# A change to a kernel

A Trainium2 kernel in Tile. Each change is traced through the code before it is run; then its result is given, and at the end why.

## The inputs

From the reference program:

~~~python
D_MODEL = 1024
BATCH = 1
SEQ = 512
DEPTH = 2
HEAD_DIM = 64
N_BRANCH = 4
BRANCH_WIDTH = D_MODEL // N_BRANCH
POOL_WINDOWS = (2, 4, 8, 16)
N_POOL_GROUPS = len(POOL_WINDOWS)
POOL_GROUP = BRANCH_WIDTH // N_POOL_GROUPS
CONV_K = 3
MOBA_HEADS = BRANCH_WIDTH // HEAD_DIM
MOBA_BLOCK = 256
MOBA_TOPK = 3
MOBA_Q_CHUNK = 64
FOX_HEADS = BRANCH_WIDTH // HEAD_DIM
FOX_Q_BLOCK = 128
D_FF = 4 * D_MODEL
ROPE_THETA = 500000.0
ROPE_DIM = HEAD_DIM // 4
ALPHA = (2 * DEPTH) ** 0.25
BETA = (8 * DEPTH) ** -0.25
LN_EPS = 1e-5
FORGET_BIAS_INIT = 2.0
IN_SPLIT_WIDTHS = (BRANCH_WIDTH,) * 10 + (FOX_HEADS, N_BRANCH * D_MODEL)
IN_WIDTH = 10 * BRANCH_WIDTH + FOX_HEADS + N_BRANCH * D_MODEL
FORGET_COL0 = 10 * BRANCH_WIDTH
kernel_name = "hybrid_parallel_pool_conv_moba_fox_block"
_drawn_inputs = setup_inputs
def setup_inputs(seed: int = 0) -> dict:
    key = jax.random.key(seed)
    ks = jax.random.split(key, 24)
    f32 = jnp.float32
    nrm = lambda k, shape, s: jax.random.normal(k, shape, f32) * s
    x = jax.random.normal(ks[0], (BATCH, SEQ, D_MODEL), f32)
    c = jax.random.normal(ks[1], (BATCH, D_MODEL), f32)
    offsets = jax.random.randint(ks[2], (BATCH, 1), 0, 1024, dtype=jnp.int32)
    positions = jnp.arange(SEQ, dtype=jnp.int32)[None, :] + offsets
    w_ada = nrm(ks[3], (DEPTH, D_MODEL, 6 * D_MODEL), D_MODEL ** -0.5)
    b_ada = nrm(ks[4], (DEPTH, 6 * D_MODEL), 0.01)
    w_in = nrm(ks[5], (DEPTH, D_MODEL, IN_WIDTH), D_MODEL ** -0.5)
    b_in_raw = nrm(ks[6], (DEPTH, IN_WIDTH), 0.01)
    forget_b = FORGET_BIAS_INIT + nrm(ks[7], (DEPTH, FOX_HEADS), 0.1)
    b_in = jnp.concatenate([b_in_raw[:, :FORGET_COL0], forget_b,
                            b_in_raw[:, FORGET_COL0 + FOX_HEADS:]], axis=-1)
    w_pool = nrm(ks[8], (DEPTH, N_POOL_GROUPS, POOL_GROUP, POOL_GROUP), POOL_GROUP ** -0.5)
    pool_scale = 1.0 + nrm(ks[9], (DEPTH, BRANCH_WIDTH), 0.02)
    conv_w = nrm(ks[10], (DEPTH, CONV_K, BRANCH_WIDTH), CONV_K ** -0.5)
    w_branch = nrm(ks[11], (DEPTH, N_BRANCH, BRANCH_WIDTH, D_MODEL), BRANCH_WIDTH ** -0.5)
    w_o = nrm(ks[12], (DEPTH, D_MODEL, D_MODEL), BETA * D_MODEL ** -0.5)
    ln1_g = 1.0 + nrm(ks[13], (DEPTH, D_MODEL), 0.02)
    ln1_b = nrm(ks[14], (DEPTH, D_MODEL), 0.02)
    w_up = nrm(ks[15], (DEPTH, D_MODEL, D_FF), D_MODEL ** -0.5)
    b_up = nrm(ks[16], (DEPTH, D_FF), 0.01)
    w_down = nrm(ks[17], (DEPTH, D_FF, D_MODEL), BETA * D_FF ** -0.5)
    ln2_g = 1.0 + nrm(ks[18], (DEPTH, D_MODEL), 0.02)
    ln2_b = nrm(ks[19], (DEPTH, D_MODEL), 0.02)
    return {"x": x, "c": c, "positions": positions, "w_ada": w_ada, "b_ada": b_ada,
            "w_in": w_in, "b_in": b_in, "w_pool": w_pool, "pool_scale": pool_scale,
            "conv_w": conv_w, "w_branch": w_branch, "w_o": w_o, "ln1_g": ln1_g, "ln1_b": ln1_b,
            "w_up": w_up, "b_up": b_up, "w_down": w_down, "ln2_g": ln2_g, "ln2_b": ln2_b}
def setup_inputs(seed=0):
    import zlib
    import numpy as np
    out = dict(_drawn_inputs(seed))
    spreads = {}
    factors = {'b_ada': 3.251, 'pool_scale': 22.263, 'b_up': 8.0}
    for name, (base, spread) in spreads.items():
        noise = np.random.default_rng([zlib.crc32(name.encode()), seed]).standard_normal(out[name].shape)
        drawn = base * np.exp(spread * noise) if base else spread * noise
        out[name] = __import__('jax').numpy.asarray(drawn.astype(out[name].dtype))
    for name, factor in factors.items():
        out[name] = (out[name] * factor).astype(out[name].dtype)
    return out
~~~

## The kernel

This version passes the check below. Parts that the changes do not touch are left out, as marked.

~~~python
from contextlib import ExitStack, nullcontext
import concourse.bass as bass
import concourse.tile as tile
from concourse import mybir
from concourse._compat import with_exitstack
F32 = mybir.dt.float32
F32R = mybir.dt.float32r
BF16 = mybir.dt.bfloat16
I32 = mybir.dt.int32
AF = mybir.ActivationFunctionType
ALU = mybir.AluOpType
AX = mybir.AxisListType
PSUM = bass.MemoryType.PSUM
P = 128
D = 1024
T = 512
NT = T // P
KD = D // P
DEPTH = 2
FF = 4096
ALPHA = (2 * DEPTH) ** 0.25
EPS = 1e-5
C_IDENT, C_ICNT, C_IW, C_INV, C_MASK, C_TRI = 0, 128, 160, 162, 163, 291
NCONST = 419
NKEPT = 163
UNITS = 25
RAW_BUFS = 2
WHL_BUFS = 4
WHB_BUFS = 2
AW_BUFS = 3
T2_BUFS = 5
T2_SLOT = 2304
W_SLOT = 2112
CP_PAD = 40
NH = 4
ATT_RATE = 1.25
ATT_RATE2 = 1.35
V_RATE = 0.75
SOON = 2
AHEAD = 200
AV_LATER = 1
ROT_FLUSH = 1
ADA_IN = 0.5
ADA_G0 = 0
ADA_GATES = 3.0
ADA_FOX = 2.4
ADA_UP = 2.2
MOD_ACT = 238
XN_ACT = 0b01
HELD_WHL = 0
IN_ORDER = 1
O_OUTER = 3
D_OUTER = 27
GROUPS = [(0, 1), (1, 1), (2, 2), (4, 2), (6, 1), (7, 1)]
START = [(t[0], int(t[1])) for t in (
    "x3 b0 p0 x0 x1 x2 L0 L1 L2 n3 A0 N3 m0 m1 B0 n2 N0 N1 c0 N2 A1 S0 t0 B1 W0 v0 S1 A2 W1 t1 v1 L3 L4 B2 M0 Q0 "
    "M1 W2 S2 A3 t2 v2 t3 B3 v3 Q1 t4 M2 W3 Q2 S3 L5 W4 M3 v4 Q3 t5 A4 B4 M4 v5 W5 S4 A5 W6 t6 Q4 M5 B5 Q5 W7 "
    "v6 S5 t7 v7 M6 R0 k0 Q6 M7 Q7").split()]
STOP = 0
PINNED = "VST"
@with_exitstack
def decoder_kernel(ctx, tc, x, c, positions, w_ada, b_ada, w_in, b_in, w_pool, pool_scale, conv_w,
                   w_branch, w_o, ln1_g, ln1_b, w_up, b_up, w_down, ln2_g, ln2_b, consts, out):
    nc = tc.nc
    G = nc.gpsimd
    pinned = set()
    class Engine:
        def __init__(self, letter, engine):
            self.letter, self.engine = letter, engine
        def __getattr__(self, name):
            f = getattr(self.engine, name)
            if self.letter not in pinned:
                return f
            def g(*args, **kwargs):
                return tc.keep_in_program_order(f(*args, **kwargs))
            return g
    V, S, TE = Engine("V", nc.vector), Engine("S", nc.scalar), Engine("T", nc.tensor)
    cp = ctx.enter_context(tc.tile_pool(name="cp", bufs=1))
    up = ctx.enter_context(tc.tile_pool(name="up", bufs=UNITS))
    wp = ctx.enter_context(tc.tile_pool(name="wp", bufs=1))
    tp = ctx.enter_context(tc.tile_pool(name="tp", bufs=T2_BUFS))
    sp = ctx.enter_context(tc.tile_pool(name="sp", bufs=6))
    cp.tile([P, CP_PAD], F32, name="pad")
    pp = ctx.enter_context(tc.tile_pool(name="pp", bufs=1, space=PSUM))
    cnt = [0]
    def nm(s):
        cnt[0] += 1
        return f"{s}_{cnt[0]}"
    def unit(shape=(P, 1024), dt=F32):
        return up.tile(list(shape), dt, tag="unit", name=nm("unit"))
    def t2(n=512, dt=F32):
        bytes_ = 2 if dt == BF16 else 4
        return tp.tile([P, T2_SLOT // bytes_], dt, tag="t2", name=nm("t2"))[:, 0:n]
    def small(n=1, tag="s1"):
        return sp.tile([P, n], F32, tag=tag, name=nm("s"))
    PB = {"mm": 3, "br": 1, "S": 2, "tr": 2}
    def bank(tag):
        return pp.tile([P, 512], F32, tag=tag, name=nm("ps_" + tag), bufs=PB[tag])
    def rd(ap):
        return ap.bitcast(F32)
    def split(hi, lo, src):
        S.copy(hi, src)
        V.tensor_tensor(lo, src, rd(hi), op=ALU.subtract)
    last_mm = [None]
    def mm3(ps, wh, wl, ah, al, first, last):
        TE.matmul(ps, wh, ah, start=first, stop=False)
        TE.matmul(ps, wh, al, start=False, stop=False)
        last_mm[0] = TE.matmul(ps, wl, ah, start=False, stop=last)
    def load(dst, src):
        ins = nc.sync.dma_start(dst, src)
        if ordered[0]:
            tc.keep_in_program_order(ins)
            ordered[1] = ins.ins.name
        else:
            tc.add_manual_dep(ins.ins, ordered[1], mybir.DependencyInfo(
                mybir.DependencyClass.NoSync, mybir.DependencyReason.DATA), reason="after the start")
        return ins
    ordered = [True, None]
    later = []
    def flush_stores():
        while later:
            G.dma_start(*later.pop(0))
    c8 = cp.tile([KD, P], F32, name="c8")
    cst = cp.tile([P, NKEPT], F32, name="cst")
    cst2 = t2()[:, 0:NCONST - NKEPT]
    S.dma_start(c8, c[0].rearrange("(r p) -> r p", p=P))
    S.dma_start(cst, consts[:, 0:NKEPT])
    aw0 = []
    for a in range(2):
        aw0.append(unit((P, 4, 2, P)))
        for q in range(2):
            S.dma_start(aw0[a][:, :, q],
                        w_ada[0, 512 * a:512 * a + 512, q * D:q * D + P].rearrange("(k p) m -> p k m", p=P))
    posi = t2(dt=I32)
    ident = cst[:, C_IDENT:C_IDENT + P]
    mhalf = cp.tile([P, 1], F32, name="mhalf")
    G.memset(mhalf, -0.5)
    uT = wp.tile([P, KD, 2, T], F32R, name="uT")
    HALF = [slice(0, 512), slice(512, 1024)]
    scol, ccol = cp.tile([P, KD], F32, name="scol"), cp.tile([P, KD], F32, name="ccol")
    ps = bank("tr")
    TE.transpose(ps[:, :KD], c8, ident[:KD, :KD])
    V.tensor_copy(ccol, ps[:, :KD])
    S.activation(scol, ccol, AF.Tanh, scale=0.5)
    V.tensor_scalar(scol, scol, 1.0, 0.5, op0=ALU.add, op1=ALU.mult)
    V.tensor_tensor(scol, scol, ccol, op=ALU.mult)
    def mean_rstd(xt, sums):
        nmean, rstd = small(), small()
        if len(sums) == 2:
            V.tensor_scalar(nmean, sums[0], sums[1], -1.0 / D, op0=ALU.add, op1=ALU.mult)
        else:
            V.tensor_scalar(nmean, sums[0], -1.0 / D, None, op0=ALU.mult)
        S.activation(t2(1024, BF16), xt, AF.Square, bias=nmean, accum_out=rstd)
        return nmean, rstd
    def finish_rstd(rstd):
        V.tensor_scalar(rstd, rstd, 1.0 / D, EPS, op0=ALU.mult, op1=ALU.add)
        G.tensor_tensor(rstd, rstd, mhalf, op=ALU.pow)
    def statistics(xt, by_act):
        if by_act:
            s0, mean, rstd = small(), small(), small()
            S.activation(t2(1024, BF16), xt, AF.Identity, scale=-1.0 / D, accum_out=s0)
            S.activation(t2(1024, BF16), xt, AF.Square, bias=s0, accum_out=rstd)
            V.tensor_scalar(mean, s0, -1.0, None, op0=ALU.mult)
            finish_rstd(rstd)
            return mean, rstd
        st, mv, rstd = small(12, "bn"), small(2, "mv"), small()
        for h in range(2):
            V.bn_stats(st[:, 6 * h:6 * h + 6], xt[:, HALF[h]])
        V.bn_aggr(mv, st.rearrange("p (a b) -> p a b", a=2))
        V.tensor_scalar(rstd, mv[:, 1:2], EPS, None, op0=ALU.add)
        G.tensor_tensor(rstd, rstd, mhalf, op=ALU.pow)
        return mv, rstd
    def normalize(xt, mv, rstd, by_act):
        if by_act:
            nb = small()
            V.tensor_scalar(nb, mv[:, 0:1], rstd, -1.0, op0=ALU.mult, op1=ALU.mult)
            S.activation(xt, xt, AF.Identity, bias=nb, scale=rstd)
        else:
            V.tensor_scalar(xt, xt, mv[:, 0:1], rstd, op0=ALU.subtract, op1=ALU.mult)
    maskb = cp.tile([P, T], BF16, name="maskb")
    tri = cp.tile([P, P], F32R, name="tri")
    ones32 = cp.tile([P, 2], F32, name="ones32")
    ones = cp.tile([P, P], F32R, name="ones")
    V.tensor_scalar(ones32, ident[:, 0:2], 0.0, 1.0, op0=ALU.mult, op1=ALU.add)
    def constants():
        V.tensor_scalar(ones, ident, 0.0, 1.0, op0=ALU.mult, op1=ALU.add)
        G.memset(maskb[:, 0:T - P], 0.0)
        V.tensor_copy(maskb[:, T - P:T], cst2[:, C_MASK - NKEPT:C_MASK - NKEPT + P])
        V.tensor_copy(tri, cst2[:, C_TRI - NKEPT:C_TRI - NKEPT + P])
    B_IN, B_GATE, B_UP, B_CONV, B_PS, B_ADA = 0, 20, 52, 84, 90, 92
    ADA_ROW = {0: B_ADA, 1: B_ADA + 8, 3: B_ADA + 16, 4: B_ADA + 24}
    cols, hgate, qbias, stage = [], [], [], []
    def bias_rows(l):
        st = unit()[:, 0:P]
        stage.append(st)
        def place(dst, src):
            if l:
                load(dst, src)
            else:
                G.dma_start(dst, src)
        def rows(dst, src, n):
            place(st[dst:dst + n, :], src.rearrange("(r p) -> r p", p=P))
        rows(B_ADA, b_ada[l, 0:2 * D], 16)
        rows(B_ADA + 16, b_ada[l, 3 * D:5 * D], 16)
        rows(B_IN, b_in[l, 0:2560], 20)
        rows(B_GATE, b_in[l, 2564:6660], 32)
        rows(B_UP, b_up[l], 32)
        place(st[B_CONV:B_CONV + 6, :], conv_w[l].rearrange("k (t p) -> (k t) p", p=P))
        rows(B_PS, pool_scale[l], 2)
    def bias_columns(l):
        st = stage[l]
        ps = bank("tr")
        n = B_ADA + 32
        TE.transpose(ps[:, :n], st[:n], ident[:n, :n])
        cl = cp.tile([P, n], F32, name=f"cols{l}")
        V.tensor_copy(cl, ps[:, :n])
        for ch in (1, 4):
            a = cl[:, ADA_ROW[ch]:ADA_ROW[ch] + KD]
            V.tensor_scalar(a, a, 1.0, None, op0=ALU.add)
        cols.append(cl)
        hg = cp.tile([P, 32], F32, name=f"hgate{l}")
        V.tensor_scalar(hg, cl[:, B_GATE:B_GATE + 32], 0.5, None, op0=ALU.mult)
        hgate.append(hg)
        qb = cp.tile([P, 18], F32, name=f"qb{l}")
        V.tensor_scalar(qb, cl[:, 0:18], 0.125, None, op0=ALU.mult)
        qbias.append(qb)
    dp = ctx.enter_context(tc.tile_pool(name="dp", bufs=1, space=bass.MemoryType.DRAM))
    xmid = dp.tile([2, T, D], F32, name="xmid")
    csd = dp.tile([P, 2, T], F32, name="csd")
    def angles():
        ang, kk = t2(), t2()
        V.tensor_copy(ang, posi)
        V.tensor_scalar(ang, ang, cst[:, C_INV:C_INV + 1], None, op0=ALU.mult)
        MAGIC = 12582912.0
        V.tensor_scalar(kk, ang, 0.15915494309189535, MAGIC, op0=ALU.mult, op1=ALU.add)
        V.tensor_scalar(kk, kk, MAGIC, None, op0=ALU.subtract)
        for part in (6.28125, 0.0019350051879882812, 3.0199159819812327e-07):
            V.scalar_tensor_tensor(ang, kk, -part, ang, op0=ALU.mult, op1=ALU.add)
        V.tensor_scalar(ang, ang, 3.1415925, -3.1415925, op0=ALU.min, op1=ALU.max)
        return ang, kk
    def rotary_tables(cossin, ang, kk):
        COS, SIN = cossin[:, 0], cossin[:, 1]
        S.activation(SIN, ang, AF.Sin)
        S.activation(kk, ang, AF.Sin, scale=0.5)
        V.tensor_tensor(kk, kk, kk, op=ALU.mult)
        V.tensor_scalar(COS, kk, -2.0, 1.0, op0=ALU.mult, op1=ALU.add)
        G.dma_start(csd, cossin)
    adac = [[None] * 6 for _ in range(DEPTH)]
    gate_row = [[None] * 6 for _ in range(DEPTH)]
    def ada_chunk(l, ch):
        acc = unit()
        gate = ch in (2, 5)
        if gate:
            G.memset(acc, 0.0)
            load(acc[0:1, :], b_ada[l:l + 1, ch * D:(ch + 1) * D])
        aws = []
        def load_next():
            h, k = divmod(len(aws), KD)
            aw = wp.tile([P, 512], F32, tag="aw", name=nm("aw"), bufs=AW_BUFS)
            c0 = ch * D + h * 512
            load(aw, w_ada[l, k * P:(k + 1) * P, c0:c0 + 512])
            aws.append(aw)
        for n in range(AW_BUFS):
            load_next()
        yield
        for n in range(2 * KD):
            h, k = divmod(n, KD)
            a = acc[:, h * 512:h * 512 + 512]
            if k == 0 and not gate:
                ins = V.tensor_scalar(a, aws[n], scol[:, 0:1], None, op0=ALU.mult)
            else:
                ins = V.scalar_tensor_tensor(a, aws[n], scol[:, k:k + 1], a, op0=ALU.mult, op1=ALU.add)
            if last_mm[0] is not None:
                tc.add_manual_dep(ins.ins, last_mm[0].ins.name, mybir.DependencyInfo(
                    mybir.DependencyClass.NoSync, mybir.DependencyReason.DATA), reason="behind the tile")
            if len(aws) < 2 * KD:
                load_next()
            yield
        hl = unit((P, 2, 512), F32R)
        up_, lo_ = slice(0, 64), slice(64, 128)
        for h in range(2):
            t = t2()[up_]
            S.copy(t, acc[lo_, HALF[h]])
            V.tensor_tensor(t, acc[up_, HALF[h]], t, op=ALU.add)
            S.copy(hl[up_, h], t)
            V.tensor_tensor(hl[lo_, h], t, rd(hl[up_, h]), op=ALU.subtract)
        yield
        if gate:
            row = unit()
            gate_row[l][ch] = row
        else:
            ac = cp.tile([P, KD], F32, name=f"ada{l}_{ch}")
            adac[l][ch] = ac
        def sums(h):
            ps = bank("br")
            TE.matmul(ps, ones, hl[:, h], start=True, stop=True)
            if gate:
                S.copy(row[:, HALF[h]], ps)
            else:
                d = t2().rearrange("p (t m) -> p t m", m=P)
                V.tensor_tensor(d, ps.rearrange("p (t m) -> p t m", m=P), ident.unsqueeze(1).broadcast_to([P, 4, P]),
                                op=ALU.mult)
                V.reduce_sum(ac[:, 4 * h:4 * h + 4], d, axis=AX.X)
                if h:
                    V.tensor_tensor(ac, ac, cols[l][:, ADA_ROW[ch]:ADA_ROW[ch] + KD], op=ALU.add)
        soon.append([0, lambda: sums(0)])
        soon.append([1, lambda: sums(1)])
    pending = []
    ada_debt = [0.0]
    def ada_step(rate=1):
        ada_debt[0] += rate
        while ada_debt[0] >= 1.0:
            ada_debt[0] -= 1.0
            while pending:
                try:
                    next(pending[0])
                    break
                except StopIteration:
                    pending.pop(0)
    def ada_flush():
        while pending:
            ada_step()
        soon_step(True)
    between = []
    soon = []
    def soon_step(all=False):
        for f in list(soon):
            f[0] -= 1
            if f[0] < 0 or all:
                soon.remove(f)
                f[1]()
    debt = [0.0]
    def between_step(rate):
        debt[0] += rate
        while debt[0] >= 1.0:
            debt[0] -= 1.0
            while between:
                try:
                    next(between[0])
                    break
                except StopIteration:
                    between.pop(0)
    def between_flush():
        while between:
            between_step(1)
    def inside(k, rate):
        if k % 4 == 0:
            ada_step(ada_rate[0] / 2)
        elif k % 4 == 2:
            between_step(rate / 2)
        elif k == 5:
            soon_step()
    def norm_tail(xt, gb, bb, ps):
        sums = [small(), small()]
        for h in range(2):
            cs = HALF[h]
            V.scalar_tensor_tensor(xt[:, cs], xt[:, cs], ALPHA, ps[h], op0=ALU.mult, op1=ALU.add,
                                   accum_out=sums[h])
        nmean, rstd = mean_rstd(xt, sums)
        t = unit()
        V.scalar_tensor_tensor(t, xt, nmean, gb, op0=ALU.add, op1=ALU.mult)
        finish_rstd(rstd)
        sums = [small(), small()]
        for h in range(2):
            cs = HALF[h]
            V.scalar_tensor_tensor(xt[:, cs], t[:, cs], rstd, bb[:, cs], op0=ALU.mult, op1=ALU.add,
                                   accum_out=sums[h])
        return sums
    def modulate(l, sc, sh, xt, sums, i):
        nmean, rstd = mean_rstd(xt, sums)
        finish_rstd(rstd)
        V.tensor_tensor(nmean, nmean, rstd, op=ALU.mult)
        xn = unit()
        for h in range(2):
            if XN_ACT >> h & 1:
                S.activation(xn[:, HALF[h]], xt[:, HALF[h]], AF.Identity, bias=nmean, scale=rstd)
            else:
                V.tensor_scalar(xn[:, HALF[h]], xt[:, HALF[h]], rstd, nmean, op0=ALU.mult, op1=ALU.add)
            ps = bank("tr")
            for j in range(4):
# ... lines 381 to 392 left out
    def slot(shape, dt, tag, bufs):
        n, size = 1, (W_SLOT if tag in ("raw", "whl") else 512)
        for d in shape:
            n *= d
        t = wp.tile([P, size], dt, tag=tag, name=nm(tag), bufs=bufs)[:, 0:n]
        if len(shape) == 2:
            return t.rearrange("p (a b) -> p a b", b=shape[1])
        return t.rearrange("p (a b c) -> p a b c", b=shape[1], c=shape[2])
    def load_raw(shape, parts, tag="raw"):
        raw = slot(shape, F32, tag, RAW_BUFS)
        for dst, src in parts:
            last_load[0] = load(dst(raw), src)
        return raw
    last_load = [None]
    def whl(shape):
        return slot(shape, F32R, "whl", WHL_BUFS)
    def kcols(w, c0, n):
        return w[:, c0:c0 + n].rearrange("(k p) m -> p k m", p=P)
    def col_weights(w, c0, n=256):
        raw = load_raw((KD, n), [(lambda r: r, kcols(w, c0, n))])
        for j in range(n // P):
            t = whl((2, KD, P))
            with tc.high_priority(AHEAD):
                split(t[:, 0], t[:, 1], raw[:, :, j * P:(j + 1) * P])
            yield t
    def project(w, tiles, evac, nh):
        heads = []
        for ci, c0 in enumerate(tiles):
            for j, t in enumerate(col_weights(w, c0)):
                idx = 2 * ci + j
                if idx < nh:
# ... lines 424 to 442 left out
    ada_rate = [0]
    def token_values(l, c0, n):
        w = w_in[l]
        raw = load_raw((KD, n), [(lambda r: r, kcols(w, c0, n))])
        th, tl = whl((KD, n)), whl((KD, n))
        split(th, tl, raw)
        v2 = [unit((P, 2, 2, 4, 64), F32R) for _ in range(2)]
        z = None
        if n > 256:
            z = small(16, "z")
            zb = small(4, "zb")
            load(zb, b_in[l:l + 1, c0 + 256:c0 + n].broadcast_to([P, n - 256]))
        for i in range(NT):
            ps = bank("mm")
            cs = slice(i * P, (i + 1) * P)
# ... lines 458 to 466 left out
    OWN = [slice(0, 64), slice(64, 128)]
    def stack_queries(src):
        q = unit((P, 2, T), F32R)
        for hh in range(2):
            own, other = OWN[hh], OWN[1 - hh]
            S.copy(q[own, hh], src[own])
            V.tensor_tensor(q[other, hh], src[own], rd(q[own, hh]), op=ALU.subtract)
        return q
# ... lines 475 to 490 left out
    def attention(qk, v2, second, ys, vbias, delay):
        def logits(pr, hh, pair):
# ... lines 493 to 502 left out
            for sps in banks:
                n = sps.shape[1]
                mxs.append(small())
                rows.append(t2()[:, :n])
                V.tensor_tensor_reduce(rows[-1], sps, maskb[:, T - n:T], -1.0, 3.0e38, ALU.add, ALU.min, mxs[-1])
            for mx, pr_ in zip(mxs, rows):
                sms.append(small())
                S.activation(pr_, pr_, AF.Exp, bias=mx, scale=-1.0, accum_out=sms[-1])
            for sm, pr_ in zip(sms, rows):
# ... lines 512 to 514 left out
        def transpose(pts, i, pr_):
            tps = bank("tr")
            for j in range(i + 1):
                TE.transpose(tps[:, j * P:(j + 1) * P], pr_[:, j * P:(j + 1) * P], ident)
            src = tps.rearrange("p (j q) -> p j q", q=P)
            n = min(i + 1, 2)
            qc = slice(i * P, (i + 1) * P)
            split(pts[0][:, 0:n, qc], pts[1][:, 0:n, qc], src[:, 0:n])
            if i > 1:
                qc = slice((i - 2) * P, (i - 1) * P)
                split(pts[2][:, 0, 0:i - 1, qc], pts[2][:, 1, 0:i - 1, qc], src[:, 2:i + 1])
        def values(pr, hh, pts):
            own, other = OWN[hh], OWN[1 - hh]
            av = bank("mm")
            for j in range(NT):
                w = v2[j // 2][:, j % 2, pr, 2 * hh:2 * hh + 2].rearrange("p b d -> p (b d)")
                for a in range(2):
                    p = pts[a][:, j, j * P:T] if j < 2 else pts[2][:, a, j - 2, (j - 2) * P:2 * P]
                    TE.matmul(av[:, j * P:T], w, p, start=j + a == 0, stop=j + a == NT)
            y = t2()
            S.copy(y[own], av[other])
            V.scalar_tensor_tensor(y[own], y[own], vbias[own, pr:pr + 1], av[own], op0=ALU.add, op1=ALU.add)
            split(ys[pr][own, 0], ys[pr][own, 1], y[own])
        todo = []
        def run():
            for f in list(todo):
                f[0] -= 1
                if f[0] < 0:
                    todo.remove(f)
                    f[1]()
        for _ in range(delay):
            yield
        for pr in range(2):
            ys[pr] = unit((P, 2, T), F32R)
            for hh in range(2):
                pts = [unit((P, 2, T), F32R) for _ in range(2)] + [unit((P, 2, 2, 2 * P), F32R)]
                for pair in ((0, 1), (2, 3)):
                    run()
                    rows = logits(pr, hh, pair)
                    for i, pr_ in rows:
                        todo.append([0, lambda pts=pts, i=i, pr_=pr_: transpose(pts, i, pr_)])
                    if pair[1] == NT - 1:
                        todo.append([AV_LATER, lambda pr=pr, hh=hh, pts=pts: values(pr, hh, pts)])
                    yield
# ... lines 559 to 562 left out
    def forget_rows(z, qk, second):
        mn, e, s, s2, acc = (small(16, "lf") for _ in range(5))
        V.tensor_scalar(mn, z, 0.0, None, op0=ALU.min)
        S.activation(e, z, AF.Abs)
        S.activation(e, e, AF.Exp, scale=-1.0)
        V.tensor_scalar(s, e, 2.0, None, op0=ALU.add)
        V.reciprocal(s, s)
        V.tensor_tensor(s, s, e, op=ALU.mult)
        V.tensor_tensor(s2, s, s, op=ALU.mult)
# ... lines 572 to 574 left out
        V.scalar_tensor_tensor(acc, acc, 1.0, s, op0=ALU.add, op1=ALU.mult)
        V.scalar_tensor_tensor(acc, acc, -2.0, mn, op0=ALU.mult, op1=ALU.add)
        before = small(16, "lf")
        G.memset(before[:, 0:4], 0.0)
        for i in range(1, NT):
            V.tensor_tensor(before[:, 4 * i:4 * i + 4], before[:, 4 * i - 4:4 * i], acc[:, 4 * i - 4:4 * i], op=ALU.add)
        parts = []
        for src in (acc, before):
            hl = [sp.tile([P, 16], F32R, tag="lh", name=nm("lh"), bufs=4) for _ in range(2)]
# ... lines 584 to 588 left out
        for a in range(4):
            TE.matmul(ps[:, 0:16], tri if a < 2 else ones, parts[a], start=a == 0, stop=a == 3)
        cum = small(16, "lf")
        V.tensor_copy(cum, ps[:, 0:16])
        ch = sp.tile([P, 16], F32R, tag="lh", name=nm("ch"), bufs=4)
        V.tensor_copy(ch, cum)
        c4 = cum.rearrange("p (i h) -> p i h", h=4)
        h4 = rd(ch).rearrange("p (i h) -> p i h", h=4)
        stg = unit((P, 2, NT, 4, 32))
        stq, stk = stg[:, 0], stg[:, 1]
        G.memset(stg, 0.0)
# ... lines 600 to 610 left out
        for a in range(2):
            ps = bank("tr")
            for i in range(NT):
                TE.transpose(ps[:, i * P:(i + 1) * P], stg[:, a, i].rearrange("p h c -> p (h c)"), ident)
            for pr in range(2):
                if a == 0:
                    second[pr] = unit((P, 2, T), F32R)
                for hh in range(2):
                    own, other = OWN[hh], OWN[1 - hh]
                    if a == 0:
                        V.tensor_copy(second[pr][own, hh], rd(qk[pr][own, hh]))
                        S.copy(second[pr][other, hh], ps[other])
                    else:
                        lo = qk[2 + pr][1]
                        r0 = other.start + 32 * pr
                        r1 = other.start + 32 * (1 - pr)
                        G.memset(rd(lo[r1:r1 + 32, hh]), 0.0)
                        S.copy(lo[r0:r0 + 32, hh], ps[r0:r0 + 32])
            yield
    def bcast(row):
        b = unit()
        load(b, row.broadcast_to([P, 1024]))
        return b
    def out_project(w, grow, nk, n_outer, act, finish, g_row, b_row, xsrc):
        accs = []
        for tags in (("tr", "tr"), ("S", "S"), ("mm", "mm"), ("mm", "br")):
            accs.append([bank(t) for t in tags])
        def block(k, i, ah, al, wh, wl, halves=(0, 1)):
            cs = slice(i * P, (i + 1) * P)
            for h in halves:
                ns = slice(h * 512, h * 512 + 512)
                mm3(accs[i][h], ah[:, cs], al[:, cs], wh[:, ns], wl[:, ns], k == 0, k == nk - 1)
        held = []
        raw = None
        rows = []
        for k in range(nk):
            if k % 2 == 0:
                raw = load_raw((2, 1024), [(lambda r: r, w[k * P:(k + 2) * P, :].rearrange("(a p) m -> p a m", p=P))])
            if k < n_outer + HELD_WHL:
                t = whl((2, 1024))
                wh, wl = t[:, 0], t[:, 1]
            else:
                wh, wl = unit(dt=F32R), unit(dt=F32R)
            V.tensor_tensor(raw[:, k % 2], raw[:, k % 2], grow, op=ALU.mult)
            split(wh, wl, raw[:, k % 2])
            ah, al = act(k)
            if k < n_outer:
                for i in range(NT):
                    block(k, i, ah, al, wh, wl)
            else:
                held.append((k, ah, al, wh, wl))
            if k == nk - 2:
                with tc.issue_after(last_load[0].ins):
                    rows += [bcast(g_row), bcast(b_row)]
                    xts = [unit() for _ in range(NT)]
                    for i in range(NT):
                        load(xts[i], xsrc[i * P:(i + 1) * P, :])
        for i in range(NT):
            with tc.issue_after(last_mm[0].ins) if i and IN_ORDER else nullcontext():
                if i < NT - 1:
                    for k, ah, al, wh, wl in held:
                        block(k, i, ah, al, wh, wl)
                else:
                    for h in range(2):
                        for k, ah, al, wh, wl in held:
                            block(k, i, ah, al, wh, wl, (h,))
            finish(i, xts[i], rows, accs[i])
    def first_projection(w, tiles, evac):
        n = 2 * len(tiles)
        banks = [bank(t) for t in ("mm", "mm", "mm", "br", "S", "S")[:n]]
        ada01 = cp.tile([P, 2, KD], F32, name="ada01")
        adac[0][0], adac[0][1] = ada01[:, 0], ada01[:, 1]
        wts = [None] * KD
        def load_ada(k0, g):
            kp = 4 // g
            aw = [unit((P, kp, 2, g * P)) for _ in range(2 * g)]
            for a, t in enumerate(aw):
                for q in range(2):
                    load(t[:, :, q], kcols(w_ada[0, kp * P * a:kp * P * (a + 1)], q * D + k0 * P, g * P))
            return aw
        def load_rows(k):
            raw = unit((P, n // 2, 256))
            a = 0
            while a < n // 2:
                b = a + 1
                while b < n // 2 and tiles[b] == tiles[b - 1] + 256:
                    b += 1
                load(raw[:, a:b].rearrange("p a m -> p (a m)"),
                     w[k * P:(k + 1) * P, tiles[a]:tiles[b - 1] + 256])
                a = b
            return raw
        def ada_first(k0, g, aw, both, part):
            kp = 4 // g
            for kk in range(4 * part, 4 * part + 4):
                src = aw[kk // kp][:, kk % kp].rearrange("p q m -> p (q m)")
                acc = both[:, kk % 2]
                if kk < 2:
                    V.tensor_scalar(acc, src, scol[:, kk:kk + 1], None, op0=ALU.mult)
                else:
                    V.scalar_tensor_tensor(acc, src, scol[:, kk:kk + 1], acc, op0=ALU.mult, op1=ALU.add)
            if part:
                V.tensor_tensor(both[:, 0], both[:, 0], both[:, 1], op=ALU.add)
        def ada_sums(k0, g, acc):
            ps = bank("tr")
            for m in range(2 * g):
                TE.matmul(ps[:, 2 * m:2 * m + 2], acc[:, m * P:(m + 1) * P], ones32, start=True, stop=True)
            V.tensor_tensor(ada01[:, :, k0:k0 + g],
                            ps[:, 0:4 * g].rearrange("p (q t a) -> p q t a", q=2, a=2)[:, :, :, 0],
                            cols[0][:, B_ADA:B_ADA + 16].rearrange("p (q k) -> p q k", q=2)[:, :, k0:k0 + g],
                            op=ALU.add)
        xT = [None] * KD
        def transpose(k):
            xT[k] = bank("tr")
            for i in range(NT):
                TE.transpose(xT[k][:, i * P:(i + 1) * P], xs[i][:, k * P:(k + 1) * P], ident)
        def prepare(k):
            ps = xT[k]
            v = t2()
            S.activation(v, ps, AF.Identity, bias=adac[0][0][:, k:k + 1], scale=adac[0][1][:, k:k + 1])
            split(uT[:, k, 0], uT[:, k, 1], v)
        def weights(k, raw):
            wts[k] = whl((2, n // 2, 256))
            split(wts[k][:, 0], wts[k][:, 1], raw)
        def products(k, part):
            for m in range(n // 2 * part, n // 2 * (part + 1)):
                ms = slice((m % 2) * P, (m % 2) * P + P)
                mm3(banks[m], wts[k][:, 0, m // 2, ms], wts[k][:, 1, m // 2, ms], uT[:, k, 0], uT[:, k, 1],
                    k == 0, k == KD - 1)
        raws, aws, accs = [None] * KD, [aw0], []
        def loads(gi):
            k0, g = GROUPS[gi]
            if gi:
                aws.append(load_ada(k0, g))
            for k in range(k0, k0 + g):
                raws[k] = load_rows(k)
        def first(gi, part):
            if not part:
                accs.append(unit((P, 2, 2 * GROUPS[gi][1] * P)))
            ada_first(*GROUPS[gi], aws[gi], accs[gi], part)
        def load_x(i):
            load(xs[i], x[0, i * P:(i + 1) * P, :])
        xs = [unit() for _ in range(NT)]
        stats = [None] * NT
        pinned.update(PINNED)
        for step in START:
            f, i = step
            if f == "x":
                load_x(i)
            elif f == "L":
                loads(i)
            elif f == "n":
                stats[i] = statistics(xs[i], False)
            elif f == "m":
                stats[i] = statistics(xs[i], True)
            elif f in "ND":
                normalize(xs[i], *stats[i], f == "N")
            elif f in "AB":
                first(i, f == "B")
            elif f == "S":
                ada_sums(*GROUPS[i], accs[i][:, 0])
            elif f == "b":
                bias_rows(0)
            elif f == "c":
                bias_columns(0)
            elif f == "p":
                G.dma_start(posi, positions.broadcast_to([P, T]))
                G.dma_start(cst2, consts[:, NKEPT:NCONST])
            elif f == "k":
                constants()
            elif f == "t":
                transpose(i)
            elif f == "v":
                prepare(i)
            elif f == "W":
                weights(i, raws[i])
            elif f in "MQ":
                products(i, f == "Q")
            elif f == "R":
                angs = angles()
        if STOP:
            return
        ordered[0] = False
        pinned.clear()
        for m in (0, 1, 2, 3, 4, 5):
            evac(m, banks[m])
        rotary_tables(cossin(), *angs)
    for l in range(DEPTH):
        pending += [ada_chunk(l, ch) for ch in (2, 3, 4)]
        qk = [None] * 4
        qf2 = [None] * 2
        def rotary_evac(idx, ps):
            scale = 0.125 if idx < 2 else 1.0
            b = (qbias[l] if idx < 2 else cols[l])[:, 8 + idx:9 + idx]
            if idx % 2 == 0:
                qf2[idx // 2] = unit((P, 2, T))
            S.activation(qf2[idx // 2][:, idx % 2], ps, AF.Identity, bias=b, scale=scale)
        SWAP = [p ^ 8 if p < 16 else p for p in range(32)]
        def rotate():
            COS, SIN = cs_[0][:, 0], cs_[0][:, 1]
            for idx in (0, 2, 1, 3):
                qf = qf2[idx // 2][:, idx % 2]
                a = t2()
                V.stream_shuffle(a, qf, SWAP)
                V.tensor_tensor(qf, qf, COS, op=ALU.mult)
                V.tensor_tensor(a, a, SIN, op=ALU.mult)
                V.tensor_tensor(qf, qf, a, op=ALU.add)
                if idx < 2:
                    qk[idx] = stack_queries(qf)
                else:
                    qk[idx] = stack_keys(qf)
                yield
        fqk = [None] * 4
        def fox_evac(idx, ps):
            if idx < 2:
                qf = t2()
                S.activation(qf, ps, AF.Identity, bias=qbias[l][:, 14 + idx:15 + idx], scale=0.125)
                fqk[idx] = stack_queries(qf)
            else:
                fqk[idx] = stack_keys(ps, cl[:, 14 + idx:15 + idx])
        def first_evac(idx, ps):
            if idx < 4:
                rotary_evac(idx, ps)
            else:
                fox_evac(idx - 4, ps)
        cs_ = []
        def cossin():
            cs_.append(unit((P, 2, T)))
            return cs_[0]
        if l:
            load(cossin(), csd)
        if l == 0:
            first_projection(w_in[l], [1024, 1280, 1792], first_evac)
            if STOP:
                return
            bias_rows(1)
            bias_columns(1)
        else:
            project(w_in[l], [1024, 1280, 1792], first_evac, NH)
        wpool = [unit((P, 2, P)), unit((P, 2, 2, P), F32R)]
        G.memset(wpool[0], 0.0)
        for g in range(4):
            hp = slice(64 * (g % 2), 64 * (g % 2) + 64)
            load(wpool[0][hp, g // 2, hp], w_pool[l, g])
        between.append(rotate())
        v2, _ = token_values(l, 1536, 256)
        if ROT_FLUSH:
            between_flush()
        split(wpool[1][:, 0], wpool[1][:, 1], wpool[0])
        y_moba, y_fox = [None, None], [None, None]
        between.append(attention(qk, v2, None, y_moba, cols[l][:, 12:14], 3))
        cl = cols[l]
        y_pool = [None, None]
        def pool_evac(idx, ps):
            pe = t2(528)
            G.memset(pe[:, 0:16], 0.0)
            pv = pe[:, 16:528]
            S.activation(pv, ps, AF.Identity, bias=cl[:, idx:idx + 1])
            cur, w = pe, 1
            sums = {}
            for lvl in range(4 if idx else 2):
                nxt = t2(528)
                if lvl < 3:
                    G.memset(nxt[:, 0:16], 0.0)
                V.tensor_tensor(nxt[:, 16:528], cur[:, 16:528], cur[:, 16 - w:528 - w], op=ALU.add)
                cur, w = nxt, 2 * w
                sums[w] = nxt
            pooled = t2()
            for g in range(2):
                hp = slice(64 * g, 64 * g + 64)
                s = sums[(2, 4, 8, 16)[2 * idx + g]]
                V.scalar_tensor_tensor(pooled[hp, :], s[hp, 16:528], cst[hp, C_IW + idx:C_IW + idx + 1],
                                       pe[hp, 16:528], op0=ALU.mult, op1=ALU.subtract)
                V.tensor_tensor(pooled[hp, 0:16], s[hp, 16:32],
                                cst[hp, C_ICNT + 16 * idx:C_ICNT + 16 * idx + 16], op=ALU.mult)
                V.tensor_tensor(pooled[hp, 0:16], pooled[hp, 0:16], pe[hp, 16:32], op=ALU.subtract)
            ph = unit((P, 2, T), F32R)
            split(ph[:, 0], ph[:, 1], pooled)
            def mix():
                yp = bank("br")
                mm3(yp, wpool[1][:, 0, idx], wpool[1][:, 1, idx], ph[:, 0], ph[:, 1], True, True)
                y = unit((P, 2, T), F32R)
                sc = cl[:, B_PS + idx:B_PS + idx + 1]
                S.activation(y[:, 0], yp, AF.Identity, scale=sc)
                V.scalar_tensor_tensor(y[:, 1], yp, sc, rd(y[:, 0]), op0=ALU.mult, op1=ALU.subtract)
                y_pool[idx] = y
            soon.append([SOON, mix])
        ada_rate[0] = ADA_IN
        ada_rate[0] = ADA_IN
        y_conv = [None, None]
        cc, zz = [None, None], [None, None]
        def conv_evac(idx, ps):
            kind, t = idx // 2, idx % 2
            if kind == 0:
                if t == 0:
                    cc2 = unit((P, 2, T))
                    cc[0], cc[1] = cc2[:, 0], cc2[:, 1]
                S.activation(cc[t], ps, AF.Identity, bias=cl[:, 4 + t:5 + t])
            elif kind == 1:
                v = t2(528)
                G.memset(v[:, 14:16], 0.0)
                V.scalar_tensor_tensor(v[:, 16:528], ps, cl[:, 6 + t:7 + t], cc[t], op0=ALU.add, op1=ALU.mult)
                z = t2()
                wc = [cl[:, B_CONV + 2 * j + t:B_CONV + 2 * j + t + 1] for j in range(3)]
# ... lines 914 to 923 left out
        def mixers_evac(idx, ps):
            if idx < 2:
                conv_evac(idx, ps)
            elif idx < 4:
                pool_evac(idx - 2, ps)
            else:
                conv_evac(idx - 2, ps)
# ... lines 931 to 934 left out
        def gates(n, ys):
            for dp in range(4):
# ... lines 937 to 939 left out
                for j in range(2):
# ... lines 941 to 944 left out
                    tb = wp.tile([P, 2, 2, P], F32R, tag="whb", name=nm("whb"), bufs=WHB_BUFS)
# ... lines 946 to 983 left out
        pending += [ada_chunk(l, 5)] + ([ada_chunk(l + 1, 0), ada_chunk(l + 1, 1)] if l + 1 < DEPTH else [])
        def finish1(i, xt, rows, ps):
            st = norm_tail(xt, *rows, ps)
            later.append((xmid[0, i * P:(i + 1) * P, :], xt))
            modulate(l, 4, 3, xt, st, i)
        out_project(w_o[l], gate_row[l][2], KD, O_OUTER, lambda k: (mhl[k][:, 0], mhl[k][:, 1]), finish1,
                    ln1_g[l:l + 1, :], ln1_b[l:l + 1, :], x[0] if l == 0 else xmid[1])
        hts = [unit((P, 2, T)) for _ in range(FF // P // 2)]
        def up_evac(idx, ps):
            r = t2()
            S.activation(r, ps, AF.Relu, bias=cl[:, B_UP + idx:B_UP + idx + 1])
            S.activation(hts[idx // 2][:, idx % 2], r, AF.Square)
# ... lines 996 to 998 left out
        def h_hl(k):
            t = unit((P, 2, T), F32R)
            split(t[:, 0], t[:, 1], hts[k // 2][:, k % 2])
            return t[:, 0], t[:, 1]
        def finish2(i, xt, rows, ps):
            last = l + 1 == DEPTH
            st = norm_tail(xt, *rows, ps)
            if last:
                for h in range(2):
                    nc.sync.dma_start(out[0, i * P:(i + 1) * P, HALF[h]], xt[:, HALF[h]])
            else:
                later.append((xmid[1][i * P:(i + 1) * P, :], xt))
                modulate(l + 1, 1, 0, xt, st, i)
        out_project(w_down[l], gate_row[l][5], FF // P, D_OUTER, h_hl, finish2,
                    ln2_g[l:l + 1, :], ln2_b[l:l + 1, :], xmid[0])
_INS = ["x", "c", "positions", "w_ada", "b_ada", "w_in", "b_in", "w_pool", "pool_scale", "conv_w",
# ... lines 1015 to 1033 left out
def kernel(**inputs):
# ... lines 1035 to 1039 left out
    for name in _INS:
        a = np.ascontiguousarray(inputs[name])
        arrays[f"in_{name}_dram"] = a
        args.append(nc.dram_tensor(f"in_{name}_dram", a.shape, mybir.dt.from_np(a.dtype), kind="ExternalInput").ap())
    cst = _constants()
    arrays["in_consts_dram"] = cst
    args.append(nc.dram_tensor("in_consts_dram", cst.shape, F32, kind="ExternalInput").ap())
    args.append(nc.dram_tensor("out_0_dram", (1, T, D), F32, kind="ExternalOutput").ap())
# ... lines 1048 to 1052 left out
~~~

## The check

Each version is built for the chip and then run in the instruction-level simulator with its race detector on. The run must end, and the outputs must be finite and agree with the reference within bounds. A version can fail by a data race, a semaphore race, a deadlock, NaN or inf, wrong values, a read of memory that it has not written, or a refusal by the build. The simulator fills memory that was never written with NaN and refuses most reads of bytes that still belong to an earlier tile. Tile gives a tile its slot at its first write; tiles of one tag take their slots in the order in which the code first writes them, while other ready work may be reordered; a deadlock over slots is found when the kernel is built.

## Change 1, to the kernel above

~~~diff
--- before.py
+++ after.py
@@ -53,7 +53,7 @@
 D_OUTER = 27
 GROUPS = [(0, 1), (1, 1), (2, 2), (4, 2), (6, 1), (7, 1)]
 START = [(t[0], int(t[1])) for t in (
-    "x3 b0 p0 x0 x1 x2 L0 L1 L2 n3 A0 N3 m0 m1 B0 n2 N0 N1 c0 N2 A1 S0 t0 B1 W0 v0 S1 A2 W1 t1 v1 L3 L4 B2 M0 Q0 "
+    "b0 p0 x2 L0 L1 L2 n3 A0 B0 e3 m0 e0 n2 m1 e1 N3 N0 N1 e2 c0 N2 A1 S0 t0 B1 W0 v0 S1 A2 W1 t1 v1 L3 L4 B2 M0 Q0 "
     "M1 W2 S2 A3 t2 v2 t3 B3 v3 Q1 t4 M2 W3 Q2 S3 L5 W4 M3 v4 Q3 t5 A4 B4 M4 v5 W5 S4 A5 W6 t6 Q4 M5 B5 Q5 W7 "
     "v6 S5 t7 v7 M6 R0 k0 Q6 M7 Q7").split()]
 STOP = 0
@@ -125,12 +125,15 @@
     cst2 = t2()[:, 0:NCONST - NKEPT]
     S.dma_start(c8, c[0].rearrange("(r p) -> r p", p=P))
     S.dma_start(cst, consts[:, 0:NKEPT])
-    aw0 = []
+    aw0, xs = [], [unit() for _ in range(NT)]
     for a in range(2):
         aw0.append(unit((P, 4, 2, P)))
         for q in range(2):
-            S.dma_start(aw0[a][:, :, q],
-                        w_ada[0, 512 * a:512 * a + 512, q * D:q * D + P].rearrange("(k p) m -> p k m", p=P))
+            tc.keep_in_program_order(nc.sync.dma_start(
+                aw0[a][:, :, q],
+                w_ada[0, 512 * a:512 * a + 512, q * D:q * D + P].rearrange("(k p) m -> p k m", p=P)))
+    for i in (3, 0, 1):
+        S.dma_start(xs[i], x[0, i * P:(i + 1) * P, :])
     posi = t2(dt=I32)
     ident = cst[:, C_IDENT:C_IDENT + P]
     mhalf = cp.tile([P, 1], F32, name="mhalf")
@@ -157,23 +160,25 @@
         G.tensor_tensor(rstd, rstd, mhalf, op=ALU.pow)
     def statistics(xt, by_act):
         if by_act:
-            s0, mean, rstd = small(), small(), small()
+            s0, mean, rstd = small(), small(1, "mean"), small(1, "rs")
             S.activation(t2(1024, BF16), xt, AF.Identity, scale=-1.0 / D, accum_out=s0)
             S.activation(t2(1024, BF16), xt, AF.Square, bias=s0, accum_out=rstd)
             V.tensor_scalar(mean, s0, -1.0, None, op0=ALU.mult)
             finish_rstd(rstd)
             return mean, rstd
-        st, mv, rstd = small(12, "bn"), small(2, "mv"), small()
+        st, mv, rstd = small(12, "bn"), small(2, "mv"), small(1, "rs")
         for h in range(2):
             V.bn_stats(st[:, 6 * h:6 * h + 6], xt[:, HALF[h]])
         V.bn_aggr(mv, st.rearrange("p (a b) -> p a b", a=2))
         V.tensor_scalar(rstd, mv[:, 1:2], EPS, None, op0=ALU.add)
         G.tensor_tensor(rstd, rstd, mhalf, op=ALU.pow)
         return mv, rstd
-    def normalize(xt, mv, rstd, by_act):
+    def negated_mean(mv, rstd):
+        nb = small(1, "nb")
+        V.tensor_scalar(nb, mv[:, 0:1], rstd, -1.0, op0=ALU.mult, op1=ALU.mult)
+        return nb
+    def normalize(xt, mv, rstd, nb, by_act):
         if by_act:
-            nb = small()
-            V.tensor_scalar(nb, mv[:, 0:1], rstd, -1.0, op0=ALU.mult, op1=ALU.mult)
             S.activation(xt, xt, AF.Identity, bias=nb, scale=rstd)
         else:
             V.tensor_scalar(xt, xt, mv[:, 0:1], rstd, op0=ALU.subtract, op1=ALU.mult)
@@ -749,7 +754,6 @@
             ada_first(*GROUPS[gi], aws[gi], accs[gi], part)
         def load_x(i):
             load(xs[i], x[0, i * P:(i + 1) * P, :])
-        xs = [unit() for _ in range(NT)]
         stats = [None] * NT
         pinned.update(PINNED)
         for step in START:
@@ -775,6 +779,8 @@
             elif f == "p":
                 G.dma_start(posi, positions.broadcast_to([P, T]))
                 G.dma_start(cst2, consts[:, NKEPT:NCONST])
+            elif f == "e":
+                stats[i] = stats[i] + (negated_mean(*stats[i]),)
             elif f == "k":
                 constants()
             elif f == "t":
~~~

### Trace

1. Hunks in order.
 - `START`: `x3`, `x0` and `x1` are dropped, `x2` stays after `b0 p0`, `B0` comes earlier, steps `e3 e0 e1 e2` are added, `N3` comes later, and `n2` now stands before `m1`. From `c0 N2 A1` on the string is unchanged.
 - Head: `xs` is created beside `aw0` (tag "unit"). The four `aw0` loads move from the Activation queue to SP with `keep_in_program_order`. `xs[3]`, `xs[0]` and `xs[1]` are loaded through `S.dma_start`.
 - `statistics`: `mean` moves to tag "mean" and `rstd` to tag "rs", both in pool `sp`, bufs 6.
 - `negated_mean` is new (tag "nb"), and `normalize` takes `nb`.
 - `first_projection` loses its local `xs`, and the step loop gains branch `e`.

2. Names. Is every moved name defined before use? `unit`, `up`, `NT`, `Engine` and `S` all stand above the new lines, and `x` is the kernel argument. The loop `for i in (3, 0, 1)` leaves `i` bound in the outer function, but `load_x(i)`, `transpose(k)` and the step loop bind their own. In `first_projection`, `xs[i]` now resolves by closure to the outer list, since the local assignment is gone. `HALF` is not used by the moved lines.

3. Are all four x tiles written before their first read? `for i in (3, 0, 1)` covers 3, 0, 1, and `x2` calls `load(xs[2], ...)`. Readers by step: n3 reads xs[3], m0 xs[0], n2 xs[2], m1 xs[1]. Each follows its write in code order, so Tile records the read after write and makes a completion wait. The sources are `x[0, i*P:(i+1)*P, :]`, [128,1024] fp32, the size of the unit tile. DMAs on different queues do not complete in issue order, but no read here relies on that.

4. `aw0` on SP. The destination `aw0[a][:, :, q]` and the source expression are the same as before, with no cast or transpose, so a hardware-queue DMA is legal from SP. `load` passes the same kind of object to `tc.keep_in_program_order`. The reader is `ada_first` at A0 and B0. For kk 0..3 it reads aw[0] and for kk 4..7 aw[1] (kp=4), so both tiles are covered.

5. Tuple arithmetic. `statistics` returns `(mean, rstd)` or `(mv, rstd)`, a 2-tuple. At e3, `stats[3] + (negated_mean(*stats[3]),)` gives three entries. N3 then calls `normalize(xs[3], mv, rstd, nb, True)`, which is five arguments for five parameters.
 - Order: n3 … e3 … N3; m0 e0 … N0; m1 e1 … N1; n2 … e2 … N2.
 - No N runs on a 2-tuple and no e runs twice. START has no D.
 - `stats` starts as None entries, and each e comes after its n or m.
 That closes on the string itself.

6. Operands of `negated_mean`: `V.tensor_scalar(nb, mv[:, 0:1], rstd, -1.0, op0=mult, op1=mult)` is the instruction that stood in `normalize`. All operands are SBUF fp32 over 128 partitions. For the m path, `mv` is `mean`, width 1, so `[:, 0:1]` is within bounds. It gives -mean·rstd, and Identity with scale `rstd` and bias `nb` gives (x-mean)·rstd. The value is unchanged.

7. Does V need a result that stands behind it?
 - V is pinned: n3 (stats, +EPS), A0, B0, e3, m0 (negate, 1/D), e0, n2, m1, e1, e2, then c0's copies.
 - e3 waits for G's pow after n3's V instruction.
 - e0 waits for G's pow, which waits for V's `finish_rstd` in m0, which waits for S's Square in m0. S at that point has only m0's Identity and Square, and these need xs[0].
 - S order is m0, m1, N3, N0, N1, N2. N3 needs nb from e3, N0 from e0, N1 from e1, all on V without waiting on a later S instruction. N2 needs e2, and V reaches e2 after e1, which needs only m1 on S, ahead of N3.
 - G is not pinned, and its mhalf memset has no inputs.
 There is no cycle.

8. B0 before c0: does it read `cols`? `ada_first` reads only aw, `scol` and `both`. `cols[0]` is read in `ada_sums` at S0, still after c0. `scol` is written in the head, behind c8 and cst; the three x loads on Activation wait for no data. Their descriptors are split over the shared DMA engines, which costs only time.

9. Unit slots (25), by first write: aw0 2, xs 3 (x3,x0,x1), stage 1, x2 1, raw0 1, L1 2+1, L2 4+2. That is 17, and the old text also has 17 at that point. A0 adds 18 and A1 19; L3 adds 4+2, reaching 25 with nothing freed. L4 wants 3 more. By then aw0 is dead after B0, stage after c0, acc0 after S0, raw0 after W0, and all of those steps stand before L4. Can the SP order block them? L0 to L3 fit without any release, so no SP load of theirs waits on a later one. L4's needed releases rest on work fed by loads already issued. The x loads on Activation claim slots at positions 3 to 5, when all are free, so SP's x2 cannot be stuck behind them.

10. Small tags. "mean" has 2 tiles, "rs" 4, "nb" 4, "bn" 2, "mv" 2, all at most 6. "s1" has only s0 of m0 and m1 in the start, where it used to take nb and rstd as well. No slot rotates under a live statistic. Later `mean_rstd` users keep "s1" with the same sequence.

11. t2 slots (5). posi and cst2 are held until R0 and k0, leaving 3. m0 writes two scratch tiles and m1 two more, each released after its own write; t2 for v0 comes later. Their code order among the t2 tiles does not change, so this closes.

12. Space. Three new tags of 6 slots, at 32 B if each slot pads to 32 B, make 576 B per partition.
 - Large printed pools: up 25·4096=102400; uT 32768; raw 16896; whl 33792; whb 4096; aw 6144; tp 11520; sum 207616.
 - cp with padding is about 5248 and old sp about 1984, giving 214848.
 - 208 KiB is 212992, which the passing text would already exceed by 1856. So the limit in force is not that nominal figure. The full 224 KiB is 229376, and the scratch reservation is not visible; `kernel` and `gates` are partly left out.
 - The total against the real limit cannot be formed. The growth is small, and the 160 B `pad` tile suggests the budget is not down to the last bytes, which is only an indication.

13. Other users of the changed functions: no printed line outside START calls `normalize` or `statistics`; `modulate` begins with `mean_rstd`. `ordered[1]` is set by every `load` in the start, the first now being x2, and by the end it names a late load as before.

14. Weighing. The riskiest new access is the read of `xs[3]` by n3 after a load on another queue, closed by the tracked write in the head. Second is the V wait in e0 on S and G, closed by S holding only m0 there. The one open matter is 576 B of SBUF. The forecast is a pass, with a build refusal for space as the main alternative.

Verdict before the run: it passes the check (chance of passing: 86 in 100).

### Result

The version passed the check.

## Why change 1 passed

A near version deadlocked:

~~~text
DeadlockException: Deadlock detected!
Tile s_43_203 (needed by I-207, InstActivation from kernel.py::75) is waiting for a slot of tag 's1' of pool 'sp' (bufs=6); all of that tag's slots are held by s_29_163, s_31_179, s_34_183, s_37_191, s_40_195, s_41_201.
If the tiles on a line above must be live at the same time, raise bufs= for their tag or give some of them another tag.
  line 1054, in kernel: with tile.TileContext(nc) as tc:
~~~

From that version to this one:

~~~diff
--- before.py
+++ after.py
@@ -161,5 +161,5 @@
     def statistics(xt, by_act):
         if by_act:
-            s0, mean, rstd = small(), small(), small()
+            s0, mean, rstd = small(), small(1, "mean"), small(1, "rs")
             S.activation(t2(1024, BF16), xt, AF.Identity, scale=-1.0 / D, accum_out=s0)
             S.activation(t2(1024, BF16), xt, AF.Square, bias=s0, accum_out=rstd)
@@ -167,5 +167,5 @@
             finish_rstd(rstd)
             return mean, rstd
-        st, mv, rstd = small(12, "bn"), small(2, "mv"), small()
+        st, mv, rstd = small(12, "bn"), small(2, "mv"), small(1, "rs")
         for h in range(2):
             V.bn_stats(st[:, 6 * h:6 * h + 6], xt[:, HALF[h]])
@@ -175,5 +175,5 @@
         return mv, rstd
     def negated_mean(mv, rstd):
-        nb = small()
+        nb = small(1, "nb")
         V.tensor_scalar(nb, mv[:, 0:1], rstd, -1.0, op0=ALU.mult, op1=ALU.mult)
         return nb
~~~

The weakest place was the slots of tag `s1` in pool `sp` (`bufs=6`). The new `START` puts `N3`, `N0` and `N1` after `m1`, so `rstd` and `nb` of tiles 3 and 0 stay live through `m1`. `S` is pinned, so the normalizing activations stand behind `m1`'s `Square`.

In the near version all of these took `s1`. Counting `nm` calls back from the message gives these likely names:
- held: `s_29_163` is `rstd` of `n3`, `s_31_179` is `nb` of `e3`, `s_34_183` is `rstd` of `m0`, `s_37_191` is `nb` of `e0`, `s_40_195` is `rstd` of `n2`, `s_41_201` is `s0` of `m1`.
- wanted: `s_43_203` is `rstd` of `m1`, first written by the `Square` with `accum_out=rstd` (I-207).

Four of the holders are freed only by `N3` and `N0`, and one by `N2`, all later on `S`. The sixth is read by I-207 itself. That is the cycle.

`small(1, "rs")`, `small(1, "nb")` and `small(1, "mean")` prevent it. In the start `rs` gets 4 tiles, `nb` 4, `mean` 2 and `s1` 2, each within 6. In the kernel before the change `N3` came ahead of `m0` and freed its pair early. The rule comes from the stated slot behaviour and the message.

On a chip. No chip run of this version is shown, and a pass in the simulator leaves that open.

The trace in hindsight. The forecast was right. Step 10 decided it, with step 7's engine orders: "No slot rotates under a live statistic" holds on recount. Step 9 is false in its count: it left out `A2`, which stands before `L3` and first writes one more unit tile. With it the tiles are 20 before `L3` and 26 after, so "reaching 25 with nothing freed" and "L0 to L3 fit without any release" do not hold; the last load of `L3` needs one release. `aw0`, `stage`, the first accumulator and the first raw tile are last used in steps before `L3`, so step 9's conclusion still stands. Step 10 left the danger unspoken: it did not count the seven `s1` tiles that would otherwise be wanted at once, and step 14 ranked the tracked read of `xs[3]` as riskiest instead of this. Step 12 rested on left-out lines and an unseen scratch reservation; the pass settles that the extra 576 B fit the build. The pass also settles step 9's unit-slot order as free of deadlock. Step 13 could speak only of printed lines.

To carry over. When a change delays the last reader of small tiles on an engine kept in program order, count per tag the tiles live at each first write against `bufs`, including the tile that the waiting instruction itself reads.
